# A change to a kernel

A Trainium2 kernel in Tile for eight cores. Each change is traced through the code before it is run; then its result is given, and at the end why.

## The inputs

From the reference program:

~~~python
D_MODEL = 1024
BATCH = 1
SEQ = 256
DEPTH = 2
CTX_LEN = 256
GRID_W = 64
N_MIXERS = 2
N_HEADS = 8
HEAD_DIM = 64
V_DIM = 2 * HEAD_DIM
QK_WIDTH = N_HEADS * 2 * HEAD_DIM
V_WIDTH = N_HEADS * V_DIM
ROPE_THETA = 10000.0
ROPE_PAIRS = HEAD_DIM // 4
N_FOURIER_GROUPS = 4
FOURIER_GROUP = D_MODEL // N_FOURIER_GROUPS
D_FF = 2816
N_MOD = 9
Q_BLOCK = 128
EPS = 1e-6
N_ATTN_LAYERS = (DEPTH + N_MIXERS - 1) // N_MIXERS
N_FOURIER_LAYERS = DEPTH // N_MIXERS
kernel_name = "hybrid_diffattn_fnet_macaron_dit_block"
_drawn_inputs = setup_float32
def setup_float32(seed: int = 0) -> dict:
    key = jax.random.key(0)
    ks = jax.random.split(key, 24)
    nrm = jax.random.normal
    f32 = jnp.float32
    NA, NF = N_ATTN_LAYERS, N_FOURIER_LAYERS
    return {
        "x": nrm(ks[0], (BATCH, SEQ, D_MODEL), f32),
        "c": nrm(ks[1], (BATCH, D_MODEL), f32),
        "ctx": nrm(ks[2], (BATCH, CTX_LEN, D_MODEL), f32),
        "c_ctx": nrm(ks[3], (D_MODEL,), f32),
        "norm_g": 1.0 + 0.05 * nrm(ks[4], (DEPTH, 3, D_MODEL), f32),
        "w_mod": 0.5 * nrm(ks[5], (DEPTH, D_MODEL, N_MOD * D_MODEL), f32) * D_MODEL ** -0.5,
        "b_mod": 0.01 * nrm(ks[6], (DEPTH, N_MOD * D_MODEL), f32),
        "ffn1_w_gu": nrm(ks[7], (DEPTH, D_MODEL, 2 * D_FF), f32) * D_MODEL ** -0.5,
        "ffn1_w_d": nrm(ks[8], (DEPTH, D_FF, D_MODEL), f32) * D_FF ** -0.5,
        "ffn2_w_gu": nrm(ks[9], (DEPTH, D_MODEL, 2 * D_FF), f32) * D_MODEL ** -0.5,
        "ffn2_w_d": nrm(ks[10], (DEPTH, D_FF, D_MODEL), f32) * D_FF ** -0.5,
        "attn_w_qkv": nrm(ks[11], (NA, D_MODEL, 2 * QK_WIDTH + V_WIDTH), f32) * D_MODEL ** -0.5,
        "attn_w_o": nrm(ks[12], (NA, V_WIDTH, D_MODEL), f32) * V_WIDTH ** -0.5,
        "attn_q_g": 1.0 + 0.05 * nrm(ks[13], (NA, HEAD_DIM), f32),
        "attn_k_g": 1.0 + 0.05 * nrm(ks[14], (NA, HEAD_DIM), f32),
        "attn_lam_q1": 0.1 * nrm(ks[15], (NA, HEAD_DIM), f32),
        "attn_lam_k1": 0.1 * nrm(ks[16], (NA, HEAD_DIM), f32),
        "attn_lam_q2": 0.1 * nrm(ks[17], (NA, HEAD_DIM), f32),
        "attn_lam_k2": 0.1 * nrm(ks[18], (NA, HEAD_DIM), f32),
        "attn_sub_g": 1.0 + 0.05 * nrm(ks[19], (NA, V_DIM), f32),
        "fourier_w": nrm(ks[20], (NF, D_MODEL, D_MODEL), f32) * D_MODEL ** -0.5,
    }
def setup_float32(seed=0):
    import zlib
    import numpy as np
    out = dict(_drawn_inputs(seed))
    spreads = {}
    factors = {'norm_g': 2.694,
     'b_mod': 3.318,
     'attn_q_g': 8.0,
     'attn_k_g': 8.0,
     'attn_lam_q1': 6.559,
     'attn_lam_k1': 8.0,
     'attn_lam_q2': 6.974,
     'attn_lam_k2': 8.0,
     'attn_sub_g': 4.837}
    for name, (base, spread) in spreads.items():
        noise = np.random.default_rng([zlib.crc32(name.encode()), seed]).standard_normal(out[name].shape)
        drawn = base * np.exp(spread * noise) if base else spread * noise
        out[name] = __import__('jax').numpy.asarray(drawn.astype(out[name].dtype))
    for name, factor in factors.items():
        out[name] = (out[name] * factor).astype(out[name].dtype)
    return out
def setup_inputs():
    return {k: jnp.asarray(v).astype(jnp.bfloat16) for k, v in setup_float32(0).items()}
~~~

## The kernel

This version passes the check below. Parts that the changes do not touch are left out, as marked.

~~~python
import math
import numpy as np
import ml_dtypes
import concourse.bass as bass
from concourse import mybir
A8 = ("core_a", "core_b", "hbm")
ALU = mybir.AluOpType
AF = mybir.ActivationFunctionType
AX = mybir.AxisListType
F32, F16, BF, I32 = mybir.dt.float32, mybir.dt.float16, mybir.dt.bfloat16, mybir.dt.int32
GRP = [list(range(8))]
FF = 352
MT = ((0, 128), (128, 128), (256, 96))
def input_shard_spec():
    return {
        "c": (None, A8),
        "c_ctx": (A8,),
        "w_mod": (None, A8, None),
        "ffn1_w_d": (None, A8, None),
        "ffn2_w_d": (None, A8, None),
        "attn_w_o": (None, A8, None),
        "fourier_w": (None, None, A8),
    }
def _consts():
    n = np.arange(256)
    ang = 2 * np.pi * np.outer(n, n) / 256
    C = (np.cos(ang) / 16).reshape(2, 128, 256).transpose(1, 0, 2).reshape(128, 512)
    S = (np.sin(ang) / 16).reshape(2, 128, 256).transpose(1, 0, 2).reshape(128, 512)
    ident = np.eye(128)
    perm = np.zeros((128, 128))
    for p in range(128):
        perm[p ^ 16, p] = 1.0
    k16 = np.concatenate([ident, perm, C, S, -S], axis=1).astype(np.float16)
    blk = np.kron(np.eye(2), np.ones((64, 64))) / 64
    kbf = np.concatenate([ident, blk, np.full((128, 128), 1 / 1024), np.full((128, 128), 1 / 128)], axis=1)
    kbf = kbf.astype(ml_dtypes.bfloat16)
    rows = np.repeat(np.arange(4, dtype=np.float32), 64)
    cols = np.tile(np.arange(64, dtype=np.float32), 4)
    inv = (10000.0 ** (-(np.arange(16, dtype=np.float32) / 16))).astype(np.float32)
    a = np.concatenate([rows[:, None] * inv, cols[:, None] * inv], axis=-1).reshape(256, 2, 16)
    cos, sin = np.cos(a), np.sin(a)
    ct = np.zeros((128, 256), np.float32)
    st = np.zeros((128, 256), np.float32)
    for p in range(128):
        ax, hh, i = (p // 32) % 2, (p // 16) % 2, p % 16
        ct[p] = cos[:, ax, i]
        st[p] = sin[:, ax, i] * (-1.0 if hh == 0 else 1.0)
    kf = np.concatenate([ct, st], axis=1).astype(np.float32)
    return k16, kbf, kf
def kernel(tc, ins, outs):
    nc = tc.nc
    V, S, P, T, Y = nc.vector, nc.scalar, nc.gpsimd, nc.tensor, nc.sync
    ET = mybir.EngineType
    NOSYNC = mybir.DependencyInfo(mybir.DependencyClass.NoSync, mybir.DependencyReason.DATA)
    SYNC = mybir.DependencyInfo(mybir.DependencyClass.Sync, mybir.DependencyReason.DATA)
    c16, cbf, cf = _consts()
    d16, dbf, dfl = nc.inline_tensor(c16, name="k16"), nc.inline_tensor(cbf, name="kbf"), nc.inline_tensor(cf, name="kfl")
    pid = Y.partition_id()
    with tc.sbuf_pool(name="sb", bufs=1) as sb, tc.sbuf_pool(name="wk", bufs=2) as wk, tc.psum_pool(name="ps", bufs=1) as ps, tc.manual_schedule(engines={ET.PE, ET.Activation, ET.DVE, ET.SP, ET.Pool}):
        def bank(tag, bufs, dt=F32):
            return ps.tile([128, 512] if dt == F32 else [128, 1024], dt, tag=tag, bufs=bufs, name=tag)
        def gu_bank(dt=F32):
            return bank("gu", 3, dt)
        def dn_bank(dt=F32):
            return bank("dn", 3, dt)
        def sm_bank(dt=F32):
            return bank("sm", 2, dt)
        MW = {"m0": 32, "m1": 64, "m2": 24, "m3": 72}
        groups = [g.split() for g in "m0 m1 | p0 p1 h0 p0 p1 h1 h0 | h1 m2 p0 p1 | h0 h1 m3 p0 | h0 p1 h1 p0 | h0 s0 p1 h1 s1 | f h0 h1 | q0 q1 o0 o1".split("|")]
        loads = []
        last = {}
        paced = [0]
        def ld(out, in_, after=None):
            i = Y.dma_start(out=out, in_=in_)
            if paced[0]:
                tc.add_manual_dep(i.ins, loads[-paced[0]].ins.name, SYNC, reason="pace")
            if after is not None:
                tc.add_manual_dep(i.ins, after.ins.name, SYNC, reason="pace")
            loads.append(i)
            return i
        craw = sb.tile([128, 2], BF, name="craw")
        doh = nc.inline_tensor(np.repeat(np.eye(8, dtype=np.float32), 128, axis=0), name="doh")
        dsel = nc.inline_tensor(np.tile(np.eye(16), (8, 1)).astype(np.float16), name="dsel")
        wm0 = sb.tile([128, 9216], BF, tag="wm", name="wm0")
        k16 = sb.tile([128, 1792], F16, name="k16s")
        kbf = sb.tile([128, 512], BF, name="kbfs")
        kfl = sb.tile([128, 512], F32, name="kfls")
        id16, perm16 = k16[:, 0:128], k16[:, 128:256]
        idbf, blk64, on1024, on128 = kbf[:, 0:128], kbf[:, 128:256], kbf[:, 256:384], kbf[:, 384:512]
        xt = [wk.tile([128, 1024], BF, tag="rv", bufs=4, name=f"xt{g}") for g in range(4)]
        xo = sb.tile([64, 1024], BF, name="xo")
        bm = sb.tile([72, 2, 128], BF, name="bm")
        ng = sb.tile([48, 128], BF, name="ng")
        tok = [ins["ctx"][0][0:128, :], ins["ctx"][0][128:256, :], ins["x"][0][0:128, :], ins["x"][0][128:256, :]]
        wgu, wd = {}, {}
        def ld_gu(l, f, parts=1):
            w = sb.tile([128, 8, 2, FF], BF, name=f"wgu{l}{f}")
            wgu[l, f] = w
            n = 8 // parts
            out = []
            for j in range(2):
                src = ins[f"ffn{f}_w_gu"][l][:, bass.ds(pid * FF + j * 2816, FF)].rearrange("(k p) f -> p k f", p=128)
                for q in range(parts):
                    out.append(lambda o=w[:, q * n:(q + 1) * n, j, :], s=src[:, q * n:(q + 1) * n, :], **kw: ld(o, s, **kw))
            return out
        def ld_d(l, f, **kw):
            w = sb.tile([128, 3, 1024], BF, name=f"wd{l}{f}")
            ld(w[:, 0:2, :], ins[f"ffn{f}_w_d"][l][0:256, :].rearrange("(k p) f -> p k f", p=128), **kw)
            ld(w[0:96, 2, :], ins[f"ffn{f}_w_d"][l][256:352, :])
            wd[l, f] = w
        S.dma_start(out=craw[:, 0:1], in_=ins["c"][0].rearrange("(p o) -> p o", o=1))
        S.preload_act_table(AF.Silu)
        Y.dma_start(out=craw[:, 1:2], in_=ins["c_ctx"].rearrange("(p o) -> p o", o=1))
        ld(wm0[:, 0:2048], ins["w_mod"][0][:, 0:2048])
        ld(xt[0][:], tok[0])
        ld(k16[:, 0:256], d16[:, 0:256])
        S.dma_start(out=ng[:], in_=ins["norm_g"].rearrange("l j (a p) -> (l j a) p", p=128))
        S.dma_start(out=bm[:], in_=ins["b_mod"].rearrange("l (b p) -> b l p", p=128))
        S.dma_start(out=kbf[:], in_=dbf[:, :])
        ld(xt[1][:], tok[1])
        gu01 = ld_gu(0, 1, 2)
        eps = sb.tile([128, 1], F32, name="eps")
        V.memset(eps[:], 1e-6)
        mhalf = sb.tile([128, 1], F32, name="mhalf")
        V.memset(mhalf[:], -0.5)
        epsr = sb.tile([1, 128], F32, name="epsr")
        V.memset(epsr[:], 1e-6)
        ones1 = sb.tile([1, 128], F32, name="ones1")
        V.memset(ones1[:], 1.0)
        wz = sb.tile([128, 128], F16, name="wz")
        V.memset(wz[:], 0.0)
        def warm(n, tile=None):
            tile = sm_bank() if tile is None else tile
            for _ in range(n):
                T.matmul(tile[:, 0:128], lhsT=wz[:], rhs=wz[:], start=True, stop=True)
        def rsqrt(out, v, w, name):
            t = wk.tile([128, w], F32, tag=f"rs_t{w}", name=name + "t")
            u = wk.tile([128, w], F32, tag=f"rs_u{w}", name=name + "u")
            V.tensor_scalar(out.bitcast(I32), v.bitcast(I32), -0.5, float(0x5F1FFFF9), ALU.mult, ALU.add)
            yield
            V.tensor_tensor(t[:], out, out, ALU.mult)
            yield
            V.scalar_tensor_tensor(u[:], t[:], -0.703952253, v, ALU.mult, ALU.mult)
            yield
            V.scalar_tensor_tensor(out, u[:], 0.703952253 * 2.38924456, out, ALU.add, ALU.mult)
            yield
            V.tensor_tensor(t[:], out, out, ALU.mult)
            yield
            V.scalar_tensor_tensor(u[:], t[:], -0.5, v, ALU.mult, ALU.mult)
            yield
            V.scalar_tensor_tensor(out, u[:], 1.5, out, ALU.add, ALU.mult)
        RC = 0.4464307894023197
        def rsqrt2(out, v, w):
            t = wk.tile([128, w], F32, tag=f"rs_t{w}", name="rt_")[0:out.shape[0], :]
            V.tensor_scalar(out.bitcast(I32), v.bitcast(I32), -0.5, 1596981248.0, ALU.mult, ALU.add)
            yield
            V.tensor_tensor(t, out, out, ALU.mult)
            yield
            V.tensor_tensor(t, t, v, ALU.mult)
            yield
            V.scalar_tensor_tensor(t, t, -3.1110840511271336, t, ALU.add, ALU.mult)
            yield
            V.scalar_tensor_tensor(out, t, 4.351175813981286, out, ALU.add, ALU.mult)
            yield
        def run(*gens):
            gens = list(gens)
            while gens:
                for g in list(gens):
                    if next(g, StopIteration) is StopIteration:
                        gens.remove(g)
        def late(g, n):
            for _ in range(n):
                yield
            yield from g
        opened = []
        def out_tile(kind):
            c = kind[0]
            if c == "p":
                return wk.tile([128, 8, 128], F16, tag="rv", bufs=4, name="rv")
            if c == "h":
                return wk.tile([128, 8, 8, 16], F16, tag="hall", bufs=4, name="hall")
            if c == "m":
                return sb.tile([128, 8, MW[kind]], F32, name="mr" + kind)
            if c == "s":
                return wk.tile([128, 1], F32, tag="rft", name="rft")
            if c == "q":
                return wk.tile([128, 1024], F16, tag="rv", bufs=4, name="rq")
            if c == "f":
                return sb.tile([128, 8, 2, 16], F16, name="fr")
            return wk.tile([128, 1024], BF, tag="xr", name="oall")
        def view(kind, t):
            if kind[0] == "h":
                return t[:].rearrange("p r a t -> p r (a t)")
            if kind[0] == "f":
                return t[:].rearrange("p a h t -> p a (h t)")
            return t[:]
        def open_next():
            if not groups or opened:
                return
            kinds = groups.pop(0)
            ts = [out_tile(k) for k in kinds]
            vs = [view(k, t) for k, t in zip(kinds, ts)]
            cm = tc.collective(replica_groups=GRP, shared_outs=vs, sems=len(kinds), stream="g" + str(len(groups) % 4))
            cc = cm.__enter__()
            opened.append((list(zip(kinds, ts, vs, cc.sems)), cm, cc))
        def exchange(kind, in_):
            open_next()
            members, cm, cc = opened[0]
            k2, t, o, sem = members.pop(0)
            assert k2 == kind, (k2, kind)
            c = kind[0]
            pat = dict(rearrange="R p S f -> S p R f") if c in "pf" else dict(rearrange="R (S t) f -> S (R t) f") if c == "q" else dict(repeat="R p f -> S (R p) f" if c in "os" else "R p f -> S p R f")
            inc = cc.remote_dma_broadcast_einops(o, in_, remote_sem=sem, **pat)
            cc.wait_inc(sem, inc, acquire=[o])
            if not members:
                opened.pop()
                cm.__exit__(None, None, None)
                open_next()
            return t
        wms = [wm0]
        cs = sb.tile([128, 2], F16, name="cs")
        S.activation(cs[:], craw[:], AF.Silu)
        cop = {}
        cz = sb.tile([128, 32], F16, name="cz")
        P.memset(cz[:], 0.0)
        S.copy(cz[:, 0:1], cs[:, 0:1])
        def mods_partial(l, b0, b1, nv, name, stream, mk=None):
            n = b1 - b0
            pm = (mk or sm_bank)()
            for b in range(b0, b1):
                T.matmul(pm[:, (b - b0) * nv:(b - b0 + 1) * nv], lhsT=wms[l][:, b * 128:(b + 1) * 128], rhs=cs[:, 0:nv], start=True, stop=True)
            mine = sb.tile([128, n * nv], F32, name=name + "p")
            cop[name] = V.tensor_copy(mine[:], pm[:, 0:n * nv])
            return exchange(stream, mine[:])
        def mods_tail(l, n, n1):
            pm = gu_bank()
            mine = sb.tile([128, n], F32, name="m1p")
            for b in range(n):
                T.matmul(pm[:, b:b + 32], lhsT=wms[l][:, b * 128:(b + 1) * 128], rhs=cz[:], start=True, stop=True)
                if b == n1:
                    yield
            yield
            V.tensor_copy(mine[:], pm[:, 0:n])
            yield exchange("m3", mine[:])
        bt = sb.tile([128, 2, 72], F32, name="bt")
        gt = sb.tile([128, 2, 3, 8], F32, name="gt")
        md = {(0, 0): sb.tile([128, 9, 8], F32, name="md00"), (0, 1): sb.tile([128, 9, 8], F32, name="md01"), (1, 0): sb.tile([128, 9, 8], F32, name="md10")}
        md16 = {}
        coef = {}
        def mods_finish(l, every, b0, b1, nv):
            n = b1 - b0
            tot = sb.tile([128, n * nv], F32, name=f"mt{l}{b0}")
            last["tot"] = V.tensor_reduce(tot[:], every[:].rearrange("p r f -> p f r"), AX.X, ALU.add)
            for v in reversed(range(nv)):
                V.tensor_tensor(md[l, v][:].rearrange("p k a -> p (k a)")[:, b0:b1], tot[:].rearrange("p (n v) -> p n v", v=nv)[:, :, v], bt[:, l, b0:b1], ALU.add)
        def mod_ab(l, v, j):
            a = sb.tile([128, 8], F32, name=f"ca{l}{v}{j}")
            last["ab"] = V.scalar_tensor_tensor(a[:], md[l, v][:, 3 * j + 1, :], 1.0, gt[:, l, j, :], ALU.add, ALU.mult)
            coef[l, v, j] = (a, md[l, v][:, 3 * j, :])
        def mod_b16(l, j, vs):
            W = 32 if len(vs) == 1 else 2
            t = sb.tile([128, 8, W], F16, name=f"sh{l}{j}")
            if W > 2:
                P.memset(t[:], 0.0)
            for i, v in enumerate(vs):
                V.tensor_scalar(t[:, :, i], md[l, v][:, 3 * j, :], 16.0 if (l, j) == (1, 1) else 1.0, None, ALU.mult)
            md16[l, j] = t
        def mod_gate(l, v, j):
            if j == 1:
                coef[l, v, "g", j] = md[l, v][:, 5, :]
            else:
                g = sb.tile([128, 8], F32, name=f"cg{l}{v}{j}")
                last["cg"] = V.tensor_scalar(g[:], md[l, v][:, 3 * j + 2, :], 8.0 if (l, j) == (0, 0) else 0.5, None, ALU.mult)
                coef[l, v, "g", j] = g[:]
        ss = [sb.tile([128, 1], F32, name=f"ss{g}") for g in range(4)]
        r0 = [sb.tile([128, 1], F32, name=f"r0{g}") for g in range(4)]
        xT = {}
        def stat(g, eng):
            junk = wk.tile([128, 1024], F16, tag="junk", name="junk")
            if eng is S:
                S.activation(junk[:], xt[g][:], AF.Square, scale=1 / 32, accum_out=ss[g][:])
            else:
                V.scalar_tensor_tensor(junk[:], xt[g][:], 1 / 1024, xt[g][:], ALU.mult, ALU.mult, accum_out=ss[g][:])
            P.tensor_scalar(ss[g][:], ss[g][:], 1e-6, None, ALU.add)
            P.tensor_tensor(r0[g][:], ss[g][:], mhalf[:], ALU.pow)
        def stat0():
            junk = wk.tile([128, 1024], F16, tag="junk", name="junk")
            sa = sb.tile([128, 1], F32, name="sa")
            S.activation(junk[:, 0:512], xt[0][:, 0:512], AF.Square, scale=1 / 32, accum_out=sa[:])
            V.scalar_tensor_tensor(junk[:, 512:1024], xt[0][:, 512:1024], 1 / 1024, xt[0][:, 512:1024], ALU.mult, ALU.mult, accum_out=ss[0][:])
            V.scalar_tensor_tensor(ss[0][:], ss[0][:], 1e-6, sa[:], ALU.add, ALU.add)
            run(rsqrt2(r0[0][:], ss[0][:], 1))
        def xnorm_v(g):
            xr = wk.tile([128, 1024], F16, tag="xr", name="xr")
            V.tensor_scalar(xr[:], xt[g][:], r0[g][:], RC if g == 0 else 1.0, ALU.mult, ALU.mult)
            return xr
        xrs = {}
        def xnorm(g, split=False):
            xr = xrs.pop(g) if g in xrs else xnorm_v(g)
            pxs = [dn_bank(F16), dn_bank(F16)] if split else [dn_bank(F16)] * 2
            for a in range(8):
                T.transpose(pxs[a // 4][:, a * 128:(a + 1) * 128], xr[:, a * 128:(a + 1) * 128], id16)
            xT[g] = pxs
        h0 = [wk.tile([128, 8, 8, 16], F16, tag="hall", bufs=4, name=f"h0{g}").rearrange("p r a t -> p (r a t)").rearrange("p (a q) -> p a q", a=8) for g in range(4)]
        def h0_evac(g, eng):
            a_, b_ = coef[0, 1 if g < 2 else 0, 0]
            for a in KO:
                src = xT[g][a // 4][:, a * 128:(a + 1) * 128]
                if eng is V or (eng is None and a < 4):
                    V.tensor_scalar(h0[g][:, a, :], src, a_[:, a:a + 1], b_[:, a:a + 1], ALU.mult, ALU.add)
                else:
                    S.activation(h0[g][:, a, :], src, AF.Identity, bias=b_[:, a:a + 1], scale=a_[:, a:a + 1])
        KO = (0, 4, 1, 5, 2, 6, 3, 7)
        wp = gu_bank()
# ... lines 315 to 318 left out
        warm(8, wp)
        pb = sm_bank(BF)
        T.transpose(pb[:, 144:192], ng[:], idbf[0:48, 0:48])
        for l in range(2):
# ... lines 323 to 325 left out
        warm(16, wp)
        xnorm(0, True)
        stat(1, S)
        gu01[0](after=cop["m00"])
        gu01[1]()
        gu01[2]()
        gu01[3]()
        ld(xt[2][:], tok[2])
        ld(wm0[:, 2048:4096], ins["w_mod"][0][:, 2048:4096])
        ld(wm0[:, 4096:6144], ins["w_mod"][0][:, 4096:6144])
        ld(xt[3][:], tok[3])
        ld_d(0, 1)
        for g in range(4):
            ld(xo[g * 16:(g + 1) * 16, :], (ins["ctx"][0] if g < 2 else ins["x"][0])[bass.ds(pid * 16 + (g % 2) * 128, 16), :])
        wq = sb.tile([128, 8, 3, 128], BF, name="wq")
        def loads_2(after):
          for j in (1, 2, 0):
            ld(wq[:, :, j, :], ins["attn_w_qkv"][0][:, bass.ds(pid * 128 + j * 1024, 128)].rearrange("(k p) f -> p k f", p=128), after=after if j == 1 else None)
          for j_, nm in enumerate(("attn_q_g", "attn_k_g")):
            for hf in range(2):
                Y.dma_start(out=qkg[hf * 64:(hf + 1) * 64, j_:j_ + 1], in_=ins[nm][0].rearrange("(p o) -> p o", o=1))
          ld(kfl[:], dfl[:, :])
          ld(wm0[:, 6144:9216], ins["w_mod"][0][:, 6144:9216])
          Y.dma_start(out=sg[:], in_=ins["attn_sub_g"][0].rearrange("(p o) -> p o", o=1))
          for j_, nm in enumerate(("attn_lam_q1", "attn_lam_k1", "attn_lam_q2", "attn_lam_k2")):
            Y.dma_start(out=lamv[:, j_, :], in_=ins[nm][:, :])
          ld(wo[:], ins["attn_w_o"][0])
          paced[0] = 2
        qkg = sb.tile([128, 2], BF, name="qkg")
        sg = sb.tile([128, 1], BF, name="sg")
        lamv = sb.tile([1, 4, 64], BF, name="lamv")
        wo = sb.tile([128, 1024], BF, name="wo")
        gu11, gu12 = [], []
        def late_loads(after):
# ... lines 360 to 364 left out
            wm1 = sb.tile([128, 9216], BF, tag="wm", name="wm1")
# ... lines 366 to 371 left out
        def loads_3():
            gu11[1](after=last["xr"])
            gu11[2]()
            ld(k16[:, 256:1792], d16[:, 256:1792])
            ld(wf[:], ins["fourier_w"][0].rearrange("(g k p) f -> p g k f", g=4, p=128))
            gu12.extend(ld_gu(1, 2, 2))
        def loads_4():
            ld_d(1, 1, after=last["cg"])
            paced[0] = 3
            gu12[0]()
            paced[0] = 2
        def loads_5():
            gu12[1](after=last["sl"])
            gu12[2]()
            gu12[3]()
        wf = sb.tile([128, 4, 2, 128], BF, name="wf")
        oh = sb.tile([128, 8], F32, name="oh")
        sel = sb.tile([128, 16], F16, name="sel")
        own5 = sb.tile([128, 1], F32, name="own5")
        warm(6, wp)
        mods_finish(0, m00, 0, 16, 2)
        mod_ab(0, 1, 0)
        h0_evac(0, None)
        xrs[1] = xnorm_v(1)
        mod_ab(0, 0, 0)
        bg = []
        def tick(n=1):
            for _ in range(n):
                if bg and next(bg[0], StopIteration) is StopIteration:
                    bg.pop(0)
        def flush():
            while bg:
                tick()
        def gu_mm(mi, rhs, l, f, mid=None):
            m0, mw = MT[mi]
            pg = gu_bank()
            for j in range(2):
                for i, k in enumerate(KO):
                    T.matmul(pg[0:mw, j * 128:(j + 1) * 128], lhsT=wgu[l, f][:, k, j, m0:m0 + mw], rhs=rhs(k), start=(i == 0), stop=(i == 7))
                if j == 0 and mid is not None:
                    mid()
            return pg
        def gu_vec(act, mi, pg, bias=None):
            mw = MT[mi][1]
            sl = wk.tile([128, 128], F32, tag="sl", bufs=3, name="sl")
            if bias is None:
                S.activation(sl[0:mw, :], pg[0:mw, 0:128], AF.Silu)
                V.scalar_tensor_tensor(act[0:mw, mi, :], pg[0:mw, 128:256], 0.0625, sl[0:mw, :], ALU.mult, ALU.mult)
            else:
                last["sl"] = S.activation(sl[0:mw, :], pg[0:mw, 0:128], AF.Silu, bias=bias[0:mw, mi:mi + 1])
                V.scalar_tensor_tensor(act[0:mw, mi, :], pg[0:mw, 128:256], bias[0:mw, 3 + mi:4 + mi], sl[0:mw, :], ALU.add, ALU.mult)
        def ffn_gu(rhs, l, f, between=()):
            act = wk.tile([128, 3, 128], F16, tag="act", bufs=3, name="act")
            between = list(between)
            for mi in range(3):
                gu_vec(act, mi, gu_mm(mi, rhs, l, f))
                if between:
                    b = between.pop(0)
                    if b is not None:
                        b()
            return act
        def ffn_bias2(l, f, j, mk):
            pm = mk()
            for jj in range(2):
                for mi, (m0, mw) in enumerate(MT):
                    c = jj * 3 + mi
                    for k in range(8):
                        T.matmul(pm[0:mw, c * 32:c * 32 + 32], lhsT=wgu[l, f][:, k, jj, m0:m0 + mw], rhs=md16[l, j][:, k, :], start=(k == 0), stop=(k == 7))
            yield
            t = sb.tile([128, 6], F32, name=f"gb{l}{f}")
            for c0, c1, mw in ((0, 2, 128), (2, 3, 96), (3, 5, 128), (5, 6, 96)):
                V.tensor_scalar(t[0:mw, c0:c1], pm[0:mw, c0 * 32:c1 * 32:32], 1.0, None, ALU.mult)
            yield t
        def ffn_bias(l, f, j, mk):
            b = ffn_bias2(l, f, j, mk)
            next(b)
            return next(b)
        def down(act, w, kts, gate, stream, mid=None, mk=None):
            part = wk.tile([128, 8, 8, 16], F16, tag="part", bufs=3, name="part")
            pds = [(mk or dn_bank)(), (mk or dn_bank)()]
            n = len(kts)
            early = [(h, i) for h in range(2) for i in range(n - 1)]
            for h, i in early + [(0, n - 1), (1, n - 1)]:
                mi, mw = kts[i]
                if i == n - 1 and h == 0 and mid is not None:
                    mid()
                for q in range(4):
                    T.matmul(pds[h][:, q * 128:(q + 1) * 128], lhsT=w(mi, mw, h * 4 + q), rhs=act(mi, mw), start=(i == 0 and q == 0), stop=(i == n - 1 and q == 3))
            flush()
            for a in range(4):
                S.activation(part[:, :, a, :], pds[0][:, a * 128:(a + 1) * 128].rearrange("p (s t) -> p s t", s=8), AF.Identity, scale=gate[:, a:a + 1])
            V.tensor_tensor(part[:].rearrange("p s a t -> p a s t")[:, 4:8], pds[1][:].rearrange("p (a s t) -> p a s t", a=4, s=8), gate[:, 4:8, None, None].to_broadcast([128, 4, 8, 16]), ALU.mult)
            return exchange("p" + stream, part[:].rearrange("p s a t -> p s (a t)"))
        def ffn_down(act, l, f, gate, stream, mid=None):
            return down(lambda mi, mw: act[0:mw, mi, :], lambda mi, mw, a: wd[l, f][0:mw, mi, a * 128:(a + 1) * 128], [(i, m[1]) for i, m in enumerate(MT)], gate, stream, mid)
        def resid_sum(rv, xr):
            psu = sm_bank()
            for r in range(8):
                T.matmul(psu[:, 0:128], lhsT=id16, rhs=rv[:, r, :], start=(r == 0), stop=(r == 7))
            last["xr"] = V.tensor_tensor(xr[:].rearrange("p a t -> p (a t)"), xr[:].rearrange("p a t -> p (a t)"), psu[:, 0:128], ALU.add)
        st = ("0", "1")
        acts = [None] * 4
        hA = [None] * 4
        def rms_mm(pm, sq):
            T.matmul(pm, lhsT=epsr[:], rhs=ones1[:, 0:16], start=True, stop=False)
            for a in range(8):
                T.matmul(pm, lhsT=on1024, rhs=sq[:, a, :], start=False, stop=(a == 7))
        def normA(g):
            a_, b_ = coef[0, 1 if g < 2 else 0, 1]
            resid_sum(rvs[g], xres[g])
            sq = wk.tile([128, 8, 16], BF, tag="sq", bufs=3, name="sq")
            S.activation(sq[:], xres[g][:], AF.Square)
            xa = wk.tile([128, 8, 16], F32, tag="xaf", name="xaf")
            V.tensor_tensor(xa[:], xres[g][:], a_[:, :, None].to_broadcast([128, 8, 16]), ALU.mult)
            yield
            pm = sm_bank()
            rr = wk.tile([128, 16], F32, tag="rr", bufs=3, name="rr")
            for a in range(8):
                T.matmul(pm[:, 0:16], lhsT=on1024, rhs=sq[:, a, :], start=(a == 0), stop=(a == 7))
            S.activation(rr[:], pm[:, 0:16], AF.Ln, bias=eps[:])
            S.activation(rr[:], rr[:], AF.Exp, scale=-0.5)
            yield
            V.tensor_tensor(xa[:], xa[:], rr[:, None, :].to_broadcast([128, 8, 16]), ALU.mult)
            xs = wk.tile([128, 8, 16], F16, tag="xa", bufs=3, name="xs")
            last["xs"] = V.tensor_tensor(xs[:], xa[:], b_[:, :, None].to_broadcast([128, 8, 16]), ALU.add)
            hA[g] = exchange("h" + st[g % 2], xs[:].rearrange("p a t -> p (a t)"))
        rvs = [None] * 4
        xres = []
        def own_rows():
            po = sm_bank(BF)
            for a in range(8):
                T.transpose(po[:, a * 64:(a + 1) * 64], xo[:, a * 128:(a + 1) * 128], idbf[0:64, 0:64])
            for g in range(4):
                t = sb.tile([128, 8, 16], F32, name=f"xres{g}")
                V.tensor_copy(t[:], po[:, 0:512].rearrange("p (a q) -> p a q", a=8)[:, :, g * 16:(g + 1) * 16])
                xres.append(t)
        mm = {}
        def m01_send():
            mm["01"] = mods_partial(0, 16, 48, 2, "m01", "m1")
        gf = sb.tile([128, 2, 2], F32, name="gf")
        qkg16 = sb.tile([128, 2], F16, name="qkg16")
        def qk_gains():
            pgx = sm_bank()
            T.matmul(pgx[:, 0:2], lhsT=id16, rhs=qkg16[:], start=True, stop=True)
            T.matmul(pgx[:, 2:4], lhsT=perm16, rhs=qkg16[:], start=True, stop=True)
            V.tensor_copy(gf[:].rearrange("p s j -> p (s j)"), pgx[:, 0:4])
            V.tensor_scalar(gf[:, :, 0], gf[:, :, 0], 0.125, None, ALU.mult)
        lp = sb.tile([1, 2, 64], F32, name="lp")
        ls = sb.tile([1, 2], F32, name="ls")
        le = sb.tile([1, 2], F32, name="le")
        nl = sb.tile([1, 1], F32, name="nl")
        sgs = sb.tile([128, 1], F32, name="sgs")
        def lam_1():
            V.tensor_tensor(lp[:], lamv[:, 0::2, :], lamv[:, 1::2, :], ALU.mult)
            V.tensor_reduce(ls[:], lp[:], AX.X, ALU.add)
            V.tensor_scalar(sgs[:], sg[:], 0.8, None, ALU.mult)
        stat(2, S)
        acts[0] = wk.tile([128, 3, 128], F16, tag="act", bufs=3, name="act")
        pgs = [gu_bank() for _ in range(3)]
        for j, ks in ((0, KO), (1, (0, 1, 2, 3)), (1, (4, 5, 6, 7))):
            if ks[0] == 4:
                xnorm(1)
                h0_evac(1, V)
            for mi, (m0, mw) in enumerate(MT):
                for k in ks:
                    T.matmul(pgs[mi][0:mw, j * 128:(j + 1) * 128], lhsT=wgu[0, 1][:, k, j, m0:m0 + mw], rhs=h0[0][:, k, :], start=(k == 0), stop=(k == 7))
        for mi in range(3):
            gu_vec(acts[0], mi, pgs[mi])
        xrs.update({2: xnorm_v(2)})
        acts[1] = ffn_gu(lambda k: h0[1][:, k, :], 0, 1, between=(lambda: (stat(3, S), xnorm(2), h0_evac(2, V)), lambda: (m01_send(), loads_2(cop["m01"]), xrs.update({3: xnorm_v(3)})), lambda: xnorm(3)))
        acts[2] = ffn_gu(lambda k: h0[2][:, k, :], 0, 1, between=(lambda: h0_evac(3, V),))
        mods_finish(0, mm["01"], 16, 48, 2)
        for v in (1, 0):
            mod_gate(0, v, 0)
            mod_ab(0, v, 1)
        mod_gate(0, 0, 1)
        na = [normA(g) for g in range(4)]
        gb = {}
        rvs[0] = ffn_down(acts[0], 0, 1, coef[0, 1, "g", 0], st[0])
        acts[3] = ffn_gu(lambda k: h0[3][:, k, :], 0, 1, between=(lambda: V.tensor_copy(qkg16[:], qkg[:]), None, own_rows))
        S.preload_act_table_set("natural_log_exp_and_others")
        qk_gains()
        rvs[1] = ffn_down(acts[1], 0, 1, coef[0, 1, "g", 0], st[1])
        next(na[0])
        lam_1()
        rvs[2] = ffn_down(acts[2], 0, 1, coef[0, 0, "g", 0], st[0], lambda: run(na[0]))
        next(na[1])
        rvs[3] = ffn_down(acts[3], 0, 1, coef[0, 0, "g", 0], st[1])
        run(na[1])
        ctab = sb.tile([128, 2, 2, 256], F32, name="ctab")
        def rope_tab(s):
            for j in range(2):
                V.tensor_scalar(ctab[:, s, j, :], kfl[:, s * 256:(s + 1) * 256], gf[:, s, j:j + 1], None, ALU.mult)
        S.activation(le[:], ls[:], AF.Exp)
        V.scalar_tensor_tensor(nl[:], le[:, 1:2], -0.2, le[:, 0:1], ALU.add, ALU.subtract)
        qk = sb.tile([128, 2, 256], F16, name="qk")
        kc = sb.tile([128, 256], F16, name="kc")
        vtok = sb.tile([128, 4, 128], F16, name="vtok")
        def proj(g):
            pk = dn_bank()
            js = (1, 2) if g < 2 else (0, 1, 2)
            for j in js:
                for k in range(8):
                    T.matmul(pk[:, j * 128:(j + 1) * 128], lhsT=wq[:, k, j, :], rhs=hA[g][:, :, k, :], start=(k == 0), stop=(k == 7))
            return pk
        def qkv(g, pk):
            n0 = 1 if g < 2 else 0
            nn = 2 - n0
            t0 = (g % 2) * 128
            W = nn * 128
            r16 = wk.tile([128, 2, 128], F16, tag="r16", bufs=3, name="r16")
            sq = wk.tile([128, 2, 128], BF, tag="hsq", bufs=3, name="hsq")
            if g < 3:
                S.activation(sq[:, n0:2, :], pk[:, n0 * 128:256].rearrange("p (j t) -> p j t", t=128), AF.Square)
            V.tensor_copy(r16[:, n0:2, :], pk[:, n0 * 128:256].rearrange("p (j t) -> p j t", t=128))
            if g == 3:
                S.activation(sq[:, n0:2, :], pk[:, n0 * 128:256].rearrange("p (j t) -> p j t", t=128), AF.Square)
            vT = wk.tile([128, 128], F16, tag="vT", bufs=3, name="vT")
            S.copy(vT[:], pk[:, 256:384])
            yield
            if g >= 2:
                psw = gu_bank()
                T.matmul(psw[:, 0:256], lhsT=perm16, rhs=r16[:].rearrange("p j t -> p (j t)"), start=True, stop=True)
            pm = sm_bank()
            T.matmul(pm[:, 0:W], lhsT=blk64, rhs=sq[:, n0:2, :].rearrange("p j t -> p (j t)"), start=True, stop=True)
            yield
            r = wk.tile([128, 2, 128], F32, tag="hr", name="hr")
            rf = r[:, n0:2, :].rearrange("p j t -> p (j t)")
            S.activation(rf, pm[:, 0:W], AF.Ln, bias=eps[:])
            S.activation(rf, rf, AF.Exp, scale=-0.5)
            if g >= 2:
                if g == 3:
                    warm(10)
                m1 = wk.tile([128, 2, 128], F32, tag="m1", name="m1")
                m2 = wk.tile([128, 2, 128], F32, tag="m2", name="m2")
                P.tensor_tensor(m1[:], r16[:], ctab[:, 0, :, t0:t0 + 128], ALU.mult)
                V.tensor_tensor(m2[:], psw[:, 0:256].rearrange("p (j t) -> p j t", j=2), ctab[:, 1, :, t0:t0 + 128], ALU.mult)
                yield
                V.tensor_tensor(m1[:], m1[:], m2[:], ALU.add)
                yield
                V.tensor_tensor(qk[:, :, t0:t0 + 128], m1[:], r[:], ALU.mult)
            else:
                V.scalar_tensor_tensor(kc[:, t0:t0 + 128], r16[:, 1, :], gf[:, 0, 1:2], r[:, 1, :], ALU.mult, ALU.mult)
            yield
            pv = gu_bank(F16) if g < 2 else sm_bank(F16)
            T.transpose(pv[:, 0:128], vT[:], id16)
            S.copy(vtok[:, g, :], pv[:, 0:128])
        pq = sb.tile([128, 8, 2, 128], F16, name="pq")
        def fold(s, mk):
            pps = []
            for mt in range(2):
                pp = mk()
                pps.append(pp)
                for kt in range(2):
                    o = 256 + s * 512 + kt * 256 + mt * 128
                    T.matmul(pp[:].rearrange("p (g f) -> p g f", g=4), lhsT=k16[:, o:o + 128], rhs=wf[:, :, kt, :], start=(kt == 0), stop=(kt == 1))
            yield
            V.tensor_copy(pq[:, 0::2, s, :], pps[0][:].rearrange("p (g f) -> p g f", g=4))
            S.copy(pq[:, 1::2, s, :], pps[1][:].rearrange("p (g f) -> p g f", g=4))
        pks = [proj(0)]
        next(na[2])
        rope_tab(0)
        warm(8, gu_bank())
        next(na[2])
        next(na[3])
        warm(8, gu_bank())
        run(na[2])
        next(na[3])
        rope_tab(1)
        pks.append(proj(1))
        run(na[3])
        q0, q1 = [qkv(g, pks[g]) for g in range(2)]
        mm["02"] = mods_partial(0, 48, 72, 1, "m02", "m2", gu_bank)
        late_loads(cop["m02"])
        next(q0)
        next(q1)
        pks.append(proj(2))
        q2 = qkv(2, pks[2])
        next(q2)
        next(q0)
        next(q1)
        next(q0)
        next(q1)
        run(q0, q1)
        pks.append(proj(3))
        next(q2)
        q3 = qkv(3, pks[3])
        warm(8, gu_bank())
        next(q3)
        mods_finish(0, mm["02"], 48, 72, 1)
        mod_ab(0, 0, 2)
        mod_gate(0, 0, 2)
        mod_b16(0, 2, (0,))
        next(q3)
        run(q2, q3)
        pnl = sm_bank()
        T.matmul(pnl[:, 0:1], lhsT=ones1[:], rhs=nl[:], start=True, stop=True)
        nlam = sb.tile([128, 1], F32, name="nlam")
        V.tensor_copy(nlam[:], pnl[:, 0:1])
        es, dg = {}, {}
        def scores(qb, c):
            pS = dn_bank() if (qb, c) == (1, 1) else gu_bank()
            q_ = qk[c * 64:(c + 1) * 64, 0, qb * 128:(qb + 1) * 128]
            T.matmul(pS[:, 0:256], lhsT=q_, rhs=kc[c * 64:(c + 1) * 64, :], start=True, stop=True)
            T.matmul(pS[:, 256:512], lhsT=q_, rhs=qk[c * 64:(c + 1) * 64, 1, :], start=True, stop=True)
            nm = wk.tile([128, 1], F32, tag="nm", bufs=4, name="nm")
            V.tensor_reduce(nm[:], pS[:], AX.X, ALU.max, negate=True)
            yield
            e = wk.tile([128, 512], F16, tag="e", bufs=4, name="e")
            z = wk.tile([128, 1], F32, tag="z", bufs=4, name="z")
# ... lines 682 to 684 left out
            r = wk.tile([128, 1], F32, tag="rz", bufs=4, name="rz")
            V.reciprocal(r[:], z[:])
            d = wk.tile([128, 128], F16, tag="dg", bufs=4, name="dg")
# ... lines 688 to 692 left out
        on, pTs, aTs, pOs, ros = {}, {}, {}, {}, {}
        def att_t(qb):
            pT = [sm_bank(), sm_bank()] if qb == 0 else [dn_bank(), dn_bank()]
            for c in range(2):
                for kb in range(4):
                    T.matmul(pT[kb // 2][:, (kb % 2) * 128:(kb % 2 + 1) * 128], lhsT=es[qb, c][:, kb * 128:(kb + 1) * 128], rhs=dg[qb, c][:], start=(c == 0 and kb % 2 == 0), stop=(c == 1 and kb % 2 == 1))
            aT = wk.tile([128, 512], F16, tag="aT", name="aT")
            S.copy(aT[:, 0:256], pT[0][:, 0:256])
            V.tensor_copy(aT[:, 256:512], pT[1][:, 0:256])
            aTs[qb] = aT
        def att_pv(qb):
            pO = gu_bank()
            for kb in range(4):
                T.matmul(pO[:, 0:128], lhsT=vtok[:, kb, :], rhs=aTs[qb][:, kb * 128:(kb + 1) * 128], start=(kb == 0), stop=(kb == 3))
            osq = wk.tile([128, 128], BF, tag="osq", name="osq")
            S.activation(osq[:], pO[:, 0:128], AF.Square)
            pOs[qb] = pO, osq
        def att_rms(qb):
            pm = sm_bank()
            T.matmul(pm[:, 0:128], lhsT=on128, rhs=pOs[qb][1][:], start=True, stop=True)
            ro = wk.tile([128, 128], F32, tag="ro", name="ro")
            S.activation(ro[:], pm[:, 0:128], AF.Ln, bias=eps[:])
            S.activation(ro[:], ro[:], AF.Exp, scale=-0.5)
            t = wk.tile([128, 128], F16, tag="on", name="on")
            V.scalar_tensor_tensor(t[:], pOs[qb][0][:, 0:128], sgs[:], ro[:], ALU.mult, ALU.mult)
            on[qb] = t
        def att_out(qb, mk):
            rvs[2 + qb] = down(lambda mi, mw: on[qb][:], lambda mi, mw, a: wo[:, a * 128:(a + 1) * 128], [(0, 128)], coef[0, 0, "g", 1], st[qb], mk=mk)
        run(scores(0, 0), late(scores(0, 1), 0), late(scores(1, 0), 1), late(scores(1, 1), 1))
        gb02 = ffn_bias2(0, 2, 2, dn_bank)
# ... lines 723 to 737 left out
        def none():
            pass
        rF = {}
        def normf(g):
            resid_sum(rvs[g], xres[g])
            xs = wk.tile([128, 8, 16], F16, tag="xa", bufs=3, name="xs")
            V.tensor_tensor(xs[:], xres[g][:], coef[1, 0, 1][0][:, :, None].to_broadcast([128, 8, 16]), ALU.mult)
            hA[g] = exchange("h" + st[g % 2], xs[:].rearrange("p a t -> p (a t)"))
            sq = wk.tile([128, 8, 16], BF, tag="sq", bufs=3, name="sq")
# ... lines 747 to 753 left out
            rr = wk.tile([128, 1], F32, tag="rrf", name="rrf")
            yield from rsqrt2(rr[0:16, :], pm[0:16, 0:1], 1)
            rF[g] = exchange("s" + st[g % 2], rr[0:16, :])
        def norm(g, j, l):
            resid_sum(rvs[g], xres[g])
            sq = wk.tile([128, 8, 16], BF, tag="sq", bufs=3, name="sq")
            S.activation(sq[:], xres[g][:], AF.Square)
            xa = wk.tile([128, 8, 16], F32, tag="xaf", name="xaf")
# ... lines 762 to 766 left out
            rr = wk.tile([128, 16], F32, tag="rr", bufs=3, name="rr")
            yield from rsqrt2(rr[:], pm[:, 0:16], 16)
            xs = wk.tile([128, 8, 16], F16, tag="xa", bufs=3, name="xs")
# ... lines 770 to 774 left out
        def steps(g, n=99):
            for _ in range(n):
                if next(g, StopIteration) is StopIteration:
                    break
        def ffn_layer(l, f, gate, bias, gen3=None, gen2=None, a0=none, a2=none, amid=none, b0=none, b2=none, post=none, dn=None, late2=False):
            act = [wk.tile([128, 3, 128], F16, tag="act", bufs=3, name="act") for _ in range(2)]
            def tile_of(i, mi, mid=None, end=none):
                h = hA[2 + i]
                pg = gu_mm(mi, lambda k: h[:, :, k, :], l, f, mid)
                end()
                gu_vec(act[i], mi, pg, bias)
# ... lines 786 to 788 left out
            a0()
            tile_of(0, 1, lambda: steps(e3, 1))
            steps(e3, 1)
            tile_of(0, 2, none, lambda: steps(e3))
            rvs[2] = dn(act[0], l, f, gate, st[0], amid)
            a2()
# ... lines 795 to 797 left out
            if late2:
                tile_of(1, 2, lambda: steps(e2, 1), lambda: steps(e2, 3))
            else:
                steps(e2, 1)
                tile_of(1, 2, lambda: steps(e2))
            steps(e2)
            rvs[3] = dn(act[1], l, f, gate, st[1])
            post()
        wdg = sb.tile([128, 3, 1024], F16, name="wdg")
        gbc = []
        g16 = sb.tile([128, 8], F16, name="g16")
        def gate_rows():
            V.tensor_copy(g16[:], coef[1, 0, "g", 2])
            gbc.append(wk.tile([128, 1024], F16, tag="part", bufs=3, name="gbc"))
            for h in range(2):
                pg = gu_bank()
                for q in range(4):
                    a = h * 4 + q
                    T.matmul(pg[:, q * 128:(q + 1) * 128], lhsT=g16[:, a:a + 1].to_broadcast([128, 128]), rhs=id16, start=(q == 0), stop=(q == 3))
                S.copy(gbc[0][:, h * 512:(h + 1) * 512], pg[:])
        def gate_fold(k):
            mw = MT[k][1]
            V.tensor_tensor(wdg[0:mw, k, :], wd[1, 2][0:mw, k, :], gbc[0][0:mw, :], ALU.mult)
        def down_tok(act, l, f, gate, stream, mid=None):
            part = wk.tile([128, 1024], F16, tag="part", bufs=3, name="part")
            pds = [dn_bank(), dn_bank()]
            for h, mi in ((0, 0), (0, 1), (1, 0), (1, 1), (0, 2), (1, 2)):
                mw = MT[mi][1]
                T.matmul(pds[h][:], lhsT=act[0:mw, mi, :], rhs=wdg[0:mw, mi, h * 512:(h + 1) * 512], start=(mi == 0), stop=(mi == 2))
            V.tensor_copy(part[:, 0:512], pds[0][:])
            S.copy(part[:, 512:1024], pds[1][:])
            return exchange("q" + stream, part[:])
        xhl = [sb.tile([128, 2, 8, 16], BF, name=f"xhl{i}") for i in range(2)]
        def x_split(i):
            V.tensor_copy(xhl[i][:, 0], xres[2 + i][:])
            V.tensor_tensor(xhl[i][:, 1], xres[2 + i][:], xhl[i][:, 0], ALU.subtract)
        def x_tok(i):
            ps_ = [sm_bank(), sm_bank()] if i == 0 else [gu_bank(), gu_bank()]
            for h in range(2):
                for q in range(4):
                    for s in range(2):
                        T.matmul(ps_[h][0:16, q * 128:(q + 1) * 128], lhsT=xhl[i][:, s, h * 4 + q, :], rhs=idbf, start=(q == 0 and s == 0), stop=False)
            return ps_
        psx = {}
        stores = []
        def final(i):
            for h in range(2):
                T.matmul(psx[i][h][0:16, :], lhsT=sel[:], rhs=rvs[2 + i][:, h * 512:(h + 1) * 512], start=False, stop=True)
            ot = wk.tile([16, 1024], BF, tag="junk", name="ot")
# ... lines 847 to 850 left out
            if i == 1:
                for k, t in enumerate(stores):
                    o = Y.dma_start(out=outs[0][0][k * 128:(k + 1) * 128, :], in_=t[:])
                    if k == 0:
                        tc.add_manual_dep(o.ins, lc.ins.name, SYNC, reason="after the last partials")
# ... lines 856 to 868 left out
        gb[1, 1] = sb.tile([128, 6], F32, name="gb11")
        P.memset(gb[1, 1][:], 0.0)
        def mods1_fin():
            mods_finish(1, mm["1"], 0, 72, 1)
            mod_ab(1, 0, 0)
            gu11[3](after=last["ab"])
        def mods1_rest():
            run(fold(1, gu_bank))
            mod_gate(1, 0, 0)
            for j in (1, 2):
                mod_ab(1, 0, j)
                mod_gate(1, 0, j)
                mod_b16(1, j, (0,))
            oj = sb.tile([128, 8], F32, name="oj")
            V.tensor_tensor(oj[:], oh[:], coef[1, 0, "g", 1], ALU.mult)
            last["own"] = V.tensor_reduce(own5[:], oj[:], AX.X, ALU.add)
            loads_4()
# ... lines 886 to 888 left out
        def four_proj(g):
            hc = wk.tile([128, 8, 128], F16, tag="xr", name="hc")
            hv = hA[g][:].rearrange("p r a t -> p a r t")
            V.tensor_copy(hc[:, 0:6, :].rearrange("p a (r t) -> p a r t", r=8), hv[:, 0:6])
            S.copy(hc[:, 6:8, :].rearrange("p a (r t) -> p a r t", r=8), hv[:, 6:8])
            ph = dn_bank()
            for n_, k in enumerate((0, 1, 6, 2, 3, 7, 4, 5)):
                T.matmul(ph[:, 0:256], lhsT=hc[:, k, :], rhs=pq[:, k, :, :].rearrange("p s f -> p (s f)"), start=(n_ == 0), stop=(n_ == 7))
            return ph
        def four_tok(g, ph):
            i = g - 2
            t = wk.tile([128, 256], F16, tag="hp", name="hp")
            V.tensor_scalar(t[:], ph[:, 0:256], rF[g][:], RC, ALU.mult, ALU.mult)
            for s in range(2):
                o = 256 + (0 if s == 0 else 1024) + i * 256
                T.matmul(pf[:, 0:256], lhsT=t[:, s * 128:(s + 1) * 128], rhs=k16[:, o:o + 256], start=(i == 0 and s == 0), stop=(i == 1 and s == 1))
            if i == 0:
                for k in range(8):
                    T.matmul(pf[:, 0:1], lhsT=pq[:, k, 0, :], rhs=md16[1, 1][:, k, 0:1], start=False, stop=False)
# ... lines 908 to 918 left out
        fo = sb.tile([128, 8, 2, 16], F16, name="fo")
# ... lines 920 to 925 left out
        rr = wk.tile([128, 32], F32, tag="rr2", name="rr2")
        xaf, xsq = [], []
        for g in (2, 3):
# ... lines 929 to 931 left out
            sq = wk.tile([128, 8, 16], BF, tag="sq", bufs=3, name="sq")
# ... lines 933 to 935 left out
        for g in (2, 3):
            for a in range(8):
                T.matmul(pm[:, (g - 2) * 16:(g - 1) * 16], lhsT=on1024, rhs=xsq[g - 2][:, a, :], start=False, stop=(a == 7 and g == 3))
            xa = wk.tile([128, 8, 16], F32, tag="xaf", name="xaf")
# ... lines 940 to 945 left out
        for g in (2, 3):
            xs = wk.tile([128, 8, 16], F16, tag="xa", bufs=3, name="xs")
# ... lines 948 to 958 left out
~~~

## The check

Each version is built for the chip and then run in the instruction-level simulator with its race detector on. The run must end, and the outputs must be finite and agree with the reference within bounds. A version can fail by a data race, a semaphore race, a deadlock, NaN or inf, wrong values, a read of memory that it has not written, or a refusal by the build. The simulator fills memory that was never written with NaN and refuses most reads of bytes that still belong to an earlier tile. Tile gives a tile its slot at its first write; tiles of one tag take their slots in the order in which the code first writes them, while other ready work may be reordered; a deadlock over slots is found when the kernel is built.

## Change 1, to the kernel above

~~~diff
--- before.py
+++ after.py
@@ -525,21 +525,20 @@
             V.tensor_tensor(lp[:], lamv[:, 0::2, :], lamv[:, 1::2, :], ALU.mult)
             V.tensor_reduce(ls[:], lp[:], AX.X, ALU.add)
             V.tensor_scalar(sgs[:], sg[:], 0.8, None, ALU.mult)
-        stat(2, S)
         acts[0] = wk.tile([128, 3, 128], F16, tag="act", bufs=3, name="act")
         pgs = [gu_bank() for _ in range(3)]
         for j, ks in ((0, KO), (1, (0, 1, 2, 3)), (1, (4, 5, 6, 7))):
-            if ks[0] == 4:
+            if ks == (0, 1, 2, 3):
                 xnorm(1)
-                h0_evac(1, V)
+                h0_evac(1, None)
             for mi, (m0, mw) in enumerate(MT):
                 for k in ks:
                     T.matmul(pgs[mi][0:mw, j * 128:(j + 1) * 128], lhsT=wgu[0, 1][:, k, j, m0:m0 + mw], rhs=h0[0][:, k, :], start=(k == 0), stop=(k == 7))
         for mi in range(3):
             gu_vec(acts[0], mi, pgs[mi])
-        xrs.update({2: xnorm_v(2)})
-        acts[1] = ffn_gu(lambda k: h0[1][:, k, :], 0, 1, between=(lambda: (stat(3, S), xnorm(2), h0_evac(2, V)), lambda: (m01_send(), loads_2(cop["m01"]), xrs.update({3: xnorm_v(3)})), lambda: xnorm(3)))
-        acts[2] = ffn_gu(lambda k: h0[2][:, k, :], 0, 1, between=(lambda: h0_evac(3, V),))
+        stat(2, S)
+        acts[1] = ffn_gu(lambda k: h0[1][:, k, :], 0, 1, between=(lambda: xrs.update({2: xnorm_v(2)}), lambda: (xnorm(2), h0_evac(2, V)), lambda: (m01_send(), loads_2(cop["m01"]), stat(3, S))))
+        acts[2] = ffn_gu(lambda k: h0[2][:, k, :], 0, 1, between=(lambda: xrs.update({3: xnorm_v(3)}), lambda: (xnorm(3), h0_evac(3, V))))
         mods_finish(0, mm["01"], 16, 48, 2)
         for v in (1, 0):
             mod_gate(0, v, 0)
~~~

### Trace

1. The diff, in order.
 - `stat(2, S)` leaves its place before `acts[0]`. It touches `junk`, `ss[2]`, `r0[2]`, and the ACT and Pool queues.
 - The trigger changes from `ks[0] == 4` to `ks == (0, 1, 2, 3)`, and `h0_evac(1, V)` becomes `h0_evac(1, None)`. This touches one `dn` bank, `xr` 1 and `h0[1]`.
 - `xnorm_v(2)` moves into the first callback of `acts[1]`, and `xnorm(2)` with its evacuation into the second.
 - The third callback becomes `m01_send(), loads_2(...), stat(3, S)`. `xnorm_v(3)` and `xnorm(3)` move to the two callbacks of `acts[2]`. This touches `xr`, `dn`, `sm`, `xt[3]` and the collective queue.

2. Does the new trigger fire once? The `ks` values are KO, (0,1,2,3) and (4,5,6,7). Only trip two matches, while KO begins (0,4,...). `xnorm(1)` pops `xrs[1]`, set by `xrs[1] = xnorm_v(1)`. `coef[0,1,0]` comes from the earlier `mod_ab(0, 1, 0)`. Every operand has a writer.

3. Does `h0_evac(1, None)` collide in PSUM? Without `split`, `pxs = [dn_bank(F16)] * 2` is one bank of 1024 fp16, 2 KiB. KO gives VectorE a=0,1,2,3 and ScalarE a=4,5,6,7 in alternation, all reading that bank. The Trainium skill's PSUM page says that two engines reading one bank and quadrant raise an error. Tile tracks whole banks and orders same-bank accesses of two engines within a tensor, so these eight reads run in turn. The `h0[1]` writes are disjoint columns. This costs time only.

4. Slots. `dn` has three: `xnorm(0)` takes two, `xnorm(1)` the third. `xnorm(2)` reuses the first, freed by `h0_evac(0, None)`. `xr` has two: `xr2` needs `xr0` transposed, and `xr3` needs `xr1`, transposed in `xnorm(1)`, now earlier. `junk` keeps its order 0, 1, 2, 3. These counts raise no obstacle.

5. Is `r0[2]` ready? `stat(2, S)` is traced before `acts[1]`, and `xnorm_v(2)` after its tile 0. The Pool pair in `stat` feeds `r0[2]`, and no collective is opened between them. `xnorm(2)` then finds `xrs[2]`. In `acts[2]`, tile 0's callback sets `xrs[3]` and tile 1's consumes it. `h0[3]` is filled before `acts[3]`. Names are in order.

6. What does `m01_send()` open? `exchange("m1")` empties the group `m0 m1`, so it runs `cm.__exit__` and `open_next()`. The next group is `p0 p1 h0 p0 p1 h1 h0`. Its four `p` outputs are tag `rv`, `bufs=4`, whose four slots hold `xt[0]` to `xt[3]`. Its three `h` outputs are tag `hall`, whose slots hold `h0`. These go in as `shared_outs`, and peers may write them only after a ready signal, so that signal needs `xt[3]` released.

7. Who still reads `xt[3]` after that point? Before the change, `stat(3, S)` with its Pool `tensor_scalar` and `pow` preceded `m01_send()`. Only `xnorm_v(3)` followed, a VectorE instruction whose `r0[3]` was already queued ahead. A ready signal waiting on Pool would therefore be freed by VectorE. After the change, both `stat(3, S)` and `xnorm_v(3)` follow the opening.

8. Does this close a cycle? `manual_schedule` names `ET.Pool`, so Pool keeps code order. If the ready signal is on Pool, it precedes `P.tensor_scalar(ss[3]...)` and `P.tensor_tensor(r0[3]...)`. The signal waits for the release of `xt[3]`. That waits for `V.tensor_scalar(xr[:], xt[3][:], r0[3][:], ...)`. That waits for `r0[3]`, produced by the Pool instruction behind the signal. No instruction breaks this loop. TensorE stops as well: `xnorm(3)` needs `xr3`, ahead of the last `acts[2]` tile, so `h0[2]` is not released either.

9. Is the queue certain? Collectives and their triggers are issued on GPSIMD, but the kernel does not print which engine carries the ready signal. On SP the loop would be absent, because only `loads_2` follows there. This remains the uncertain link.

10. Remaining places. `m01_send` reads `wm0` columns 2048 to 6143, loaded earlier. `loads_2(cop["m01"])` follows its definition. `mods_finish(0, mm["01"], ...)` comes after `acts[2]`, when `mm["01"]` exists. The `sm` order is unchanged. No formula is altered.

11. Weighing. Arithmetic, slots of `dn` and `xr`, and bank sharing all hold. The one fault is the opening of the second group ahead of the Pool half of `stat(3, S)`, while its four `rv` outputs need `xt[3]`. The forecast is a slot deadlock, most likely found at build, with a pass possible if the signal is not on Pool.

Verdict before the run: it deadlocks (chance of passing: 38 in 100).

### Result

The version deadlocked.

~~~text
concourse.bass_interp.DeadlockException: Deadlock detected!
Tile rv_530 (needed by I-534, InstRemoteDMABroadcastHostgenTriggerAnt from kernel.py::204) is waiting for a slot of tag 'rv' (without tag= or offset=, a tile's tag is its name) of pool 'wk' (bufs=4); all of that tag's slots are held by rv_526, rv_527, rv_529, xt3_115.
If the tiles on a line above must be live at the same time, raise bufs= for their tag or give some of them another tag.
Core 0, ins I-535, InstRegisterAlu from kernel.py::204 deadlocked waiting for instruction I-534, InstRemoteDMABroadcastHostgenTriggerAnt from kernel.py::204 to start in instruction I-535
Core 0, ins I-553, InstTensorScalarPtr from kernel.py::284 deadlocked waiting for instruction I-535, InstRegisterAlu from kernel.py::204 to start in instruction I-553
Core 0, ins I-554, InstTensorTensor from kernel.py::285 deadlocked waiting for instruction I-553, InstTensorScalarPtr from kernel.py::284 to complete in instruction I-554
Core 0, ins I-577, InstTensorScalarPtr from kernel.py::295 deadlocked waiting for instruction I-554, InstTensorTensor from kernel.py::285 to complete in instruction I-577
Core 0, ins I-597, InstTensorScalarPtr from kernel.py::419 deadlocked waiting for instruction I-577, InstTensorScalarPtr from kernel.py::295 to start in instruction I-597
Core 0, ins I-599, InstMatmult from kernel.py::302 deadlocked waiting for instruction I-577, InstTensorScalarPtr from kernel.py::295 to complete in instruction I-599
Core 0, ins I-600, InstMatmult from kernel.py::302 deadlocked waiting for instruction I-577, InstTensorScalarPtr from kernel.py::295 to complete in instruction I-600
Core 0, ins I-600, InstMatmult from kernel.py::302 deadlocked waiting for instruction I-599, InstMatmult from kernel.py::302 to start in instruction I-600
Core 0, ins I-601, InstMatmult from kernels/tile_own_
~~~

## Trying a fix

Steps 6 to 8 found this fault: trigger I-534 needs `rv_530`, `xt3_115` holds the last `rv` slot, its reader I-577 needs I-554 and I-553, and I-553 queues behind I-535. The repair puts the Pool half of `stat(3, S)` ahead of `m01_send()`.

~~~diff
--- before.py
+++ after.py
@@ -538,5 +538,5 @@
             gu_vec(acts[0], mi, pgs[mi])
         stat(2, S)
-        acts[1] = ffn_gu(lambda k: h0[1][:, k, :], 0, 1, between=(lambda: xrs.update({2: xnorm_v(2)}), lambda: (xnorm(2), h0_evac(2, V)), lambda: (m01_send(), loads_2(cop["m01"]), stat(3, S))))
+        acts[1] = ffn_gu(lambda k: h0[1][:, k, :], 0, 1, between=(lambda: xrs.update({2: xnorm_v(2)}), lambda: (xnorm(2), h0_evac(2, V)), lambda: (stat(3, S), m01_send(), loads_2(cop["m01"]))))
         acts[2] = ffn_gu(lambda k: h0[2][:, k, :], 0, 1, between=(lambda: xrs.update({3: xnorm_v(3)}), lambda: (xnorm(3), h0_evac(3, V))))
         mods_finish(0, mm["01"], 16, 48, 2)
~~~

`r0[3]` is now computed on Pool before the trigger, so `xnorm_v(3)` can run on VectorE and release `xt[3]`. The remaining risk is tag `hall`: three opened `h` tiles precede `h0[3]`, which then needs the slot of `h0[2]`. VectorE waits there for tile 2 of `acts[2]`, whose `gu` bank was freed by `acts[1]` and whose transposes have `xr3`. That wait should end, so a pass is likely. Chance of passing: 87 in 100.

The patched version passed the check.

The pass confirms that placing `stat(3, S)` ahead of `m01_send()` removes the deadlock; the patched version was not run on a chip. The patch cures the fault for the check. It gives up only the place of `stat(3, S)` behind the opening, and the rest of change 1 stays. The code shows another place, untested: the end of the second callback of `acts[1]`. The run does not show which slot `h0[3]` took, so the forecast's `hall` wait stays unproven.

## Why change 1 failed

The rule is the message's: a tile waits until a slot of its tag is free. The code's `manual_schedule` over `ET.Pool` holds the Pool order.

Before the change `stat(3, S)` stood in the first callback of `acts[1]` and `m01_send()` in the second. `r0[3]` was thus ahead of the trigger, and only VectorE's `xnorm_v(3)` remained.

On a chip. The build stops while the instructions are being ordered, so no program exists and nothing reaches a chip.

The trace in hindsight. The cause was reached. Steps 6 to 8 decided it, and the patched version bears it out: it passed with nothing moved but `stat(3, S)`.

Step 6 is false in "whose slots hold `h0`": at that point three of the four `hall` slots had been written, by `h0[0]` to `h0[2]`. `h0[3]` is first written later, by `h0_evac(3, V)`. The three `h` outputs can take the free slot and those of `h0[0]` and `h0[1]`, so `h0[2]`, named in step 8, need not be released for them.

Step 9 left the queue open. The result settles it: the trigger stands ahead of Pool's `stat`. Step 6's premise that `m0` had been sent rests on left-out lines.

To carry over. When work moves past a call that opens a collective group, list the pool tags of the group's outputs and the tiles that hold those slots. Check that no access needed to free them stands behind the trigger in a queue that keeps code order, or depends on an instruction that does.
